# A change to a kernel

A Trainium2 kernel in Tile. Each change is traced through the code before it is run; then its result is given, and at the end why.

## The inputs

From the reference program:

~~~python
D_MODEL = 1024
BATCH = 1
SEQ = 512
DEPTH = 2
GRID_W = 64
CTX_LEN = 256
QBLOCK = 128
DIFF_HEADS = 4
DIFF_QK_DIM = 64
DIFF_V_DIM = 2 * DIFF_QK_DIM
DIFF_WIDTH = DIFF_HEADS * DIFF_V_DIM
S5_WIDTH = 512
S5_GROUP = 16
S5_GROUPS = S5_WIDTH // S5_GROUP
S5_STATE = 64
WIN_Q_HEADS = 8
WIN_KV_HEADS = 2
WIN_HEAD_DIM = 64
WIN_GROUP = WIN_Q_HEADS // WIN_KV_HEADS
WIN_WIDTH = WIN_Q_HEADS * WIN_HEAD_DIM
WINDOW = 128
ROPE_DIM = 64
N_BRANCHES = 3
D_FF = 4 * D_MODEL
ROPE_BASE = 10000.0
EPS = 1e-6
NEG_INF = -1e30
IN_WIDTHS = (2 * DIFF_HEADS * DIFF_QK_DIM, 2 * DIFF_HEADS * DIFF_QK_DIM, DIFF_WIDTH, S5_WIDTH,
             WIN_WIDTH, WIN_KV_HEADS * WIN_HEAD_DIM, WIN_KV_HEADS * WIN_HEAD_DIM, N_BRANCHES * D_MODEL)
D_IN = sum(IN_WIDTHS)
kernel_name = 'hybrid_diffattn_s5_swa_prefix_dit'
~~~

The reference program's inputs, by name, type and shape:

~~~text
x: float32 [1, 512, 1024]
c: float32 [1, 1024]
ctx: float32 [1, 256, 1024]
c_ctx: float32 [1024]
w_mod: float32 [2, 1024, 6144]
b_mod: float32 [2, 6144]
norm1_g: float32 [2, 1024]
norm2_g: float32 [2, 1024]
w_in: float32 [2, 1024, 5888]
diff_q_norm_g: float32 [2, 64]
diff_k_norm_g: float32 [2, 64]
diff_lam_q1: float32 [2, 64]
diff_lam_k1: float32 [2, 64]
diff_lam_q2: float32 [2, 64]
diff_lam_k2: float32 [2, 64]
diff_out_norm_g: float32 [2, 128]
s5_lambda_re: float32 [2, 2, 32, 64]
s5_lambda_im: float32 [2, 2, 32, 64]
s5_log_dt: float32 [2, 2, 32]
s5_b_re: float32 [2, 2, 32, 64, 16]
s5_b_im: float32 [2, 2, 32, 64, 16]
s5_c_re: float32 [2, 2, 32, 16, 64]
s5_c_im: float32 [2, 2, 32, 16, 64]
s5_d: float32 [2, 512]
s5_w_glu: float32 [2, 512, 512]
win_q_norm_g: float32 [2, 64]
win_k_norm_g: float32 [2, 64]
win_sink: float32 [2, 8]
w_proj_diff: float32 [2, 512, 1024]
w_proj_s5: float32 [2, 512, 1024]
w_proj_win: float32 [2, 512, 1024]
w_out: float32 [2, 1024, 1024]
w_ff1: float32 [2, 1024, 4096]
w_ff2: float32 [2, 4096, 1024]
~~~

## The kernel

This version passes the check below. Parts that the changes do not touch are left out, as marked.

~~~python
import math
from contextlib import ExitStack
import numpy as np
import concourse.bass as bass
import concourse.tile as tile
from concourse import mybir
FT = mybir.dt.float32
FR = mybir.dt.float32r
I32 = mybir.dt.int32
AF = mybir.ActivationFunctionType
OP = mybir.AluOpType
AX = mybir.AxisListType.X
PSUM = bass.MemoryType.PSUM
D = 1024
KT = 8
NC_ = 256
# ... lines 17 to 21 left out
EPS = 1e-6
OFF = dict(dq=0, dk=512, dv=1024, su=1536, wq=2048, wk=2560, gt=2816)
# ... lines 24 to 29 stand in the diff
        self.lanes = [0.0] * 8
# ... lines 31 to 33 left out
    def keys(ap):
        name = ap.name
        dims = list(ap.ap)
        if ap.space == bass.MemoryType.DRAM:
            return [(name, 0)]
        lo = ap.offset % max(1, dims[0][0])
        hi = lo
        for st, c in dims[1:]:
            if st > 0:
# ... lines 43 to 58 stand in the diff
                if x is not None and x[1] != same:
                    t = max(t, x[0] + far)
# ... lines 61 to 83 left out
    def op(self, e, cost, outs, ins, lat=140.0, inst=None):
        t = self.start(e, outs, ins)
        t = t + cost if e != "PE" else self.pe(t, cost, list(ins[0].ap)[0][1] / 128.0)
        self.eng[e] = t
        self.done(e, t, lat, outs, ins)
    def dma(self, e, o, i):
        t = self.start(e, [o], [i], "D")
        t = max(t, self.lanes.pop(0))
        self.eng[e] = t + 50.0
        self.hw = max(self.hw, t) + 470.0
        n = 4
        for _, c in list(o.ap):
# ... lines 96 to 98 left out
        self.lanes.append(self.bw + 900.0)
        self.done("D", self.bw + 900.0, 0.0, [o], [i])
# ... lines 101 to 107 stand in the diff
        return t
    def fresh(self, tag, bufs, tile_ap):
# ... lines 110 to 123 left out
    for _, c in list(ap.ap)[1:]:
        n *= c
    return n
class Eng:
    def __init__(self, ck, e, real):
        self.ck, self.e, self.real = ck, e, real
    def __getattr__(self, name):
        f = getattr(self.real, name)
        def call(*args, **kw):
# ... lines 133 to 139 left out
            ins = [a for a in aps if a is not out]
            n = max([_free(a) for a in aps])
# ... lines 142 to 148 stand in the diff
                c = 10.0 + 0.52 * n
# ... lines 150 to 161 left out
        self.ck = Clk()
        self.events = set()
        self.threads = []
    def spawn(self, prio, gen):
        self.threads.append([prio, self.ck.eng["PE"], gen, None])
    def fire(self, name):
        self.events.add(name)
    def run(self):
        ck = self.ck.eng
# ... lines 171 to 194 left out
def the_kernel(tc, A, out, dbg=None):
    nc = tc.nc
    P = Prog(tc, A, out, dbg)
    ck = P.ck
    V, S, PO, SY = (Eng(ck, e, r) for e, r in (("DVE", nc.vector), ("ACT", nc.scalar), ("PO", nc.gpsimd), ("SP", nc.sync)))
    fire = P.fire
    def rdy(*aps):
        return (ck.ready(*aps),)
# ... lines 203 to 206 left out
    cst = st.enter_context(tc.tile_pool(name="cst", bufs=1))
# ... lines 208 to 213 left out
    mp_ = st.enter_context(tc.tile_pool(name="mp", bufs=2))
    sp = st.enter_context(tc.tile_pool(name="sp", bufs=8))
    ps = st.enter_context(tc.tile_pool(name="ps", bufs=2, space=PSUM))
    def new(pool, shape, dt, tag, name, bufs):
        t = pool.tile(shape, dt, tag=tag, name=name, bufs=bufs)
        ck.fresh(tag, bufs, t)
        return t
    def ct(name, dt=FT):
        return new(cp_, [128, 1024], dt, "C", name, 30)
    def gt_(n, name, dt=FT):
        return new(gp_, [128, 512], dt, "g", name, 6)[:, 0:n]
    def xt_(n, name, dt=FT):
        return new(xp_, [128, 776], dt, "x", name, 6)[:, 0:n]
# ... lines 227 to 233 stand in the diff
        return new(ps, [128, 512], FT, "tr", name, 2)
# ... lines 235 to 251 left out
        def transpose(o, i, idn):
            r = nc.tensor.transpose(o, i, idn)
            ck.op("PE", 109.0, [o], [i], 197.0, r)
            return r
    PE = TE
    def tt(e, o, a, b, op):
        return e.tensor_tensor(out=o, in0=a, in1=b, op=op)
    def stt(o, a, s, b, op0, op1):
        return V.scalar_tensor_tensor(o, a, s, b, op0=op0, op1=op1)
    def ts(o, a, s1, s2=None, op0=OP.mult, op1=None, e=None):
        e = e or V
        if op1 is None:
            return e.tensor_scalar(o, a, s1, None, op0=op0)
        return e.tensor_scalar(o, a, s1, s2, op0=op0, op1=op1)
# ... lines 266 to 295 stand in the diff
    rope = cst.tile([128, 3, 4, 32], FT, name="rope")
    id16 = cst.tile([128, 16], FT, name="id16")
    sgn = cst.tile([128, 1], FT, name="sgn")
    ones = cst.tile([128, 1], FT, name="ones")
# ... lines 300 to 305 stand in the diff
    mod = cst.tile([128, 2, 48, 2], FT, name="mod")
    nsc = cst.tile([128, 2, 2, 8, 2], FT, name="nsc")
# ... lines 308 to 312 left out
        SY.dma_start(dst, bass.AP(tensor=src.tensor, offset=src.offset, ap=[[0, 128], [1, n]]))
# ... lines 314 to 370 left out
        def g(self, k, t0, n):
            if t0 >= NC_:
                return self.L[k // 2][:, k % 2, t0 - NC_:t0 - NC_ + n]
            return self.C[k // 4][:, k % 4, t0:t0 + n]
# ... lines 375 to 380 left out
        def g(self, k, t0, n):
            if t0 >= NC_:
                return self.L[k // 2][:, k % 2, t0 - NC_:t0 - NC_ + n]
            return self.C[:, k, t0:t0 + n]
# ... lines 385 to 413 left out
    def mod_thread(l, jobs, step):
        items = [(f0, vecs, k) for (f0, vecs) in jobs for k in range(8)]
# ... lines 416 to 442 stand in the diff
                        PE.matmul(pm[:, 2 * v + i_:2 * v + i_ + 1], lhsT=acc[:, 256 * v + 128 * i_:256 * v + 128 * i_ + 128], rhs=ones,
# ... lines 444 to 448 left out
    def norm_scale(l, which, vecs):
        p = 1 if which == 0 else 4
        for v in vecs:
            stt(nsc[:, l, which, :, v], mod[:, l, 8 * p:8 * p + 8, v], 1.0,
# ... lines 453 to 475 stand in the diff
            PE.matmul(pm[:, i:i + 1], lhsT=sq.acc[:, 128 * i:128 * i + 128], rhs=ones, start=True, stop=True)
        rs = rsqrt(pm[:, 0:nt], nt, 1.0 / D, "n")
        yield rdy(rs)
        rb = ptr("prb")
        for i in range(nt):
            PE.transpose(rb[:, 128 * i:128 * i + 128], rs[:, i:i + 1].to_broadcast([128, 128]), ident)
        if pre_ev is not None:
            rs = gt_(n, "nrb")
# ... lines 484 to 496 stand in the diff
        v = ap2[r0:r0 + 128 * k, c0:c0 + n].rearrange("(k p) n -> p k n", p=128)
# ... lines 498 to 511 left out
    def build_specs():
        for l in range(2):
# ... lines 514 to 540 left out
            for e in range(8):
                if e < 7:
                    f1(2 * e + 2)
                for gr in range(2 if e == 7 else 1):
                    for ch in range(2):
# ... lines 546 to 551 stand in the diff
    ready_w = []
# ... lines 553 to 559 left out
        raw = new(wrp, [128, 512], FT, "wraw", "wraw", 10)
        rv = raw.rearrange("p (k n) -> p k n", k=hk)
        for (dst, src) in srcs(qi * hk, hk):
# ... lines 563 to 567 left out
    class Wq:
        def __init__(self, k):
            self.hk, self.t = k // 4, []
# ... lines 571 to 578 stand in the diff
            cur[0] = (new(wp, [128, 2048], FR, "whi", "whi", 2), Wq(k))
            cur[1] = 0
        hi, lo = cur[0]
        raw = ring.pop(0)
# ... lines 583 to 589 stand in the diff
            ready_w.append((hi.rearrange("p (k n) -> p k n", k=k), lo))
            cur[0], cur[1] = None, 0
            cur[2] += 1
        w_fill()
    def w_fill():
        while wq[0] < len(specs) and len(ring) + cur[1] + 4 * len(ready_w) + use[0] < 9:
            w_issue()
# ... lines 597 to 607 stand in the diff
    def mm_fm(po, w, wk, c0, a, ak, t0, n):
        whi, wlo = w
        ahi, alo = a
        m = len(wk)
        for i in range(m):
            for j, (x, y) in enumerate(((whi, ahi), (whi, alo), (wlo, ahi))):
# ... lines 614 to 619 stand in the diff
# ... lines 620 to 926 left out
    def s5_main(l, need_ctx):
        c0 = 0 if need_ctx else CCH
# ... lines 929 to 997 left out
        def stage_g(i):
            z = step[i]
# ... lines 1000 to 1010 stand in the diff
# ... lines 1011 to 1013 left out
        left = [4] * 4
        def steps(i):
# ... lines 1016 to 1023 left out
            yield rdy(z["ss"])
# ... lines 1025 to 1033 stand in the diff
            if left[Q] == 0:
# ... lines 1035 to 1050 left out
    def tm_group(w, a, t0):
        po = pmm("ptm")
        ahi, alo = a
        for i in range(2):
            for k in range(8):
                for j, (x, y) in enumerate(((ahi, w[0]), (alo, w[0]), (ahi, w[1]))):
# ... lines 1057 to 1118 stand in the diff
        RG = AG if need_ctx else LG
        R = {}
        def do_su():
            for j in range(2):
                w = wnext()
                for m in range(2):
                    f0 = 256 * j + 128 * m
                    for (t0, n) in ((NC_, NL), (0, NC_)):
# ... lines 1127 to 1130 left out
                        sut = gt_(n, "sut")
# ... lines 1132 to 1138 stand in the diff
        def do_qk(gi, dst, groups, split=False):
            for j in range(2):
                w = wnext()
                for t0 in groups:
# ... lines 1143 to 1151 stand in the diff
                for m in range(2):
                    for (t0, n) in (((NC_, NL), (0, NC_)) if need_ctx else ((NC_, NL),)):
# ... lines 1154 to 1156 left out
                        yield from mm_fm(po, w, R8, 128 * m, a, R8, t0, n)
# ... lines 1158 to 1164 stand in the diff
                w = wnext()
                for t0 in AG:
# ... lines 1167 to 1173 stand in the diff
        yield f"s5{l}"
# ... lines 1175 to 1180 left out
        vv.C = ct("Vc").rearrange("p (t c) -> p t c", t=2)
# ... lines 1182 to 1192 stand in the diff
        w = wnext()
# ... lines 1194 to 1209 stand in the diff
        for i, u in enumerate(subs + [None, None]):
# ... lines 1211 to 1231 stand in the diff
        R = P.R[l]
        QT, KT, Vv = R["Q"], R["K"], R["V"]
        tiles = [(NC_ + 128 * i, T) for i in range(4)] + ([(0, NC_), (128, NC_)] if need_ctx else [])
# ... lines 1235 to 1254 stand in the diff
                for (c, n, k0) in [(0, 512, NC_), (512, 256, 0)] if nk == T else [(0, 256, 0)]:
                    for i in range(2):
                        PE.matmul(s_[:, c:c + n], lhsT=self.q2[:, i, self.m], rhs=KT.g(4 * self.m + self.hd, k0, n),
# ... lines 1258 to 1277 stand in the diff
                nb = self.nk // 128
# ... lines 1279 to 1289 left out
            def pv(self):
# ... lines 1291 to 1303 left out
                act(osb[:, 128 * hd:128 * hd + 128], o, scale=self.rc[:, 0:1])
# ... lines 1305 to 1322 stand in the diff
                P.cnt[l] += 1
# ... lines 1324 to 1326 left out
        for (t0, nk) in tiles:
# ... lines 1328 to 1332 left out
    def win_attn(l, need_ctx):
        yield f"win_in{l}"
        R = P.R[l]
        QT, KT, Vv = R["wQ"], R["wK"], R["wV"]
        tiles = [(NC_ + 128 * i, i) for i in range(4)] + ([(0, None), (128, None)] if need_ctx else [])
        class U:
            def __init__(self, t0, qi, g, v, shared, first):
                self.t0, self.qi, self.g_, self.v, self.sh, self.first = t0, qi, g, v, shared, first
                self.bl = [] if qi is None else [b for b in (qi - 1, qi, qi + 1) if 0 <= b < 4]
# ... lines 1342 to 1348 stand in the diff
                    return
                self.q2 = q2 = gt_(512, "q2", FR).rearrange("p (s v t) -> p s v t", s=2, v=2)
                q = QT.g(self.g_, self.t0, 128)
                for v in range(2):
# ... lines 1353 to 1360 stand in the diff
                off = 512 - 128 * nb
                for (c, n, k0) in [(512, 256, 512)] + ([(off, 128 * nb, 128 * self.bl[0])] if nb else []):
                    for i in range(2):
                        PE.matmul(s_[:, c:c + n], lhsT=self.q2[:, i, v], rhs=KT[v][:, k0:k0 + n], start=i == 0, stop=i == 1)
                self.s_ = s_[:, off:768]
            def soft_a(self):
                nb, qi, s_ = self.nb, self.qi, self.s_
                hd = 4 * self.v + self.g_
                if nb and qi > 0:
# ... lines 1370 to 1388 stand in the diff
            def tr(self):
# ... lines 1390 to 1420 left out
        cnt = [0]
        units = []
        for (t0, qi) in tiles:
# ... lines 1424 to 1428 left out
    def y_thread(l, src, ctx, ev, done, wait=()):
# ... lines 1430 to 1433 left out
        groups = ((NC_, NL), (0, NC_)) if ctx else ((NC_, NL),)
        for (t0, n) in groups:
            for k in (0, 2):
                SY.dma_start(yr.two(k, t0, n), src[:, k:k + 2, t0:t0 + n])
        yh, yl = Act4("yh", FR, ctx), Act4("yl", FR, ctx)
        for (t0, n) in groups:
            for k in range(4):
                yield rdy(yr.g(k, t0, n))
                act(yh.g(k, t0, n), yr.g(k, t0, n))
                tt(V, yl.g(k, t0, n), yr.g(k, t0, n), yh.g(k, t0, n).bitcast(FT), OP.subtract)
# ... lines 1444 to 1449 stand in the diff
        yh, yl = Act4("ysh", FR, False), Act4("ysl", FR, False)
        for (t0, n) in groups:
# ... lines 1452 to 1461 left out
            for m in range(4):
                v = gr.g(m, t0, n)
                pz = pmm("pz")[:, 0:n]
# ... lines 1465 to 1478 stand in the diff
        tgs = []
        items = [((1, 0, 2)[b], mo, t0, n) for b in range(3) for mo in range(8) for (t0, n) in groups]
        pos = [0]
        def tload():
            if pos[0] < len(items):
# ... lines 1484 to 1486 left out
                tgs.append(tg)
# ... lines 1488 to 1493 stand in the diff
            if b == 0:
# ... lines 1495 to 1504 left out
            for ch in range(2):
                w = wnext()
                for mi in range(4):
                    mo = 4 * ch + mi
                    for (t0, n) in groups:
# ... lines 1510 to 1515 left out
                        else:
# ... lines 1517 to 1527 stand in the diff
    def fps(name, ctx, n):
# ... lines 1529 to 1531 left out
    def ffn(l, h, f, groups, evs, after):
        hid = {}
        def ff1(j, first):
# ... lines 1535 to 1540 left out
                def g(self, k, t0, n):
                    if t0 >= NC_:
                        return hl[self.s][:, k, t0 - NC_:t0 - NC_ + n]
                    return hc[:, k, self.s, t0:t0 + n]
# ... lines 1545 to 1550 left out
            for i, (t0, n, ev) in order:
# ... lines 1552 to 1556 left out
                act(r, po, AF.Relu)
# ... lines 1558 to 1564 stand in the diff
                def __init__(self, s):
                    self.s = s
                def g(self, k, t0, n):
                    return hid[2 * e + k // 2][self.s].g(k % 2, t0, n)
            a = (HH(0), HH(1))
            full = groups if l == 0 else [(NC_, NL, 0)]
            for gi, gr in enumerate([(g_,) for g_ in groups] if last else [full]):
                sq = Sq(gr[0][1]) if last and l == 0 else None
                for ch in range(2):
                    w = wnext()
                    for mi in range(4):
                        for (t0, n, v) in gr:
                            po = fps("pf2", t0 == 0, n)
                            yield from mm_fm(po, w, R4, 128 * mi, a, R4, t0, n)
# ... lines 1579 to 1585 stand in the diff
        yield from ff1(0, True)
# ... lines 1587 to 1593 left out
    def out_tokens(h, t0, n):
        for i in range(n // 128):
            for k0 in range(0, 8, 4):
# ... lines 1597 to 1600 left out
                act(o, pt)
# ... lines 1602 to 1608 stand in the diff
        xs = [ct(f"xs{i}") for i in range(6)]
# ... lines 1610 to 1615 left out
        ml = mod_pe_loads(0, (0, 1))
# ... lines 1617 to 1648 left out
        for l in range(2):
# ... lines 1650 to 1679 left out
            for gi, (t0, n, v) in enumerate(groups):
                sq = Sq(n)
                for j in range(4):
                    w = wnext()
                    for i in range(2):
# ... lines 1685 to 1687 left out
                        yield from mm_fm(po, w, R8, 128 * i, m, R8, t0, n)
# ... lines 1689 to 1700 stand in the diff
                    if gi == 0:
# ... lines 1702 to 1763 left out
    src = {n: np.ascontiguousarray(inputs[n]) for n in _INS}
# ... lines 1765 to 1773 left out
~~~

## The check

Each version is built for the chip and then run in the instruction-level simulator with its race detector on. The run must end, and the outputs must be finite and agree with the reference within bounds. A version can fail by a data race, a semaphore race, a deadlock, NaN or inf, wrong values, a read of memory that it has not written, or a refusal by the build. The simulator fills memory that was never written with NaN and refuses most reads of bytes that still belong to an earlier tile. Tile gives a tile its slot at its first write; tiles of one tag take their slots in the order in which the code first writes them, while other ready work may be reordered; a deadlock over slots is found when the kernel is built.

## Change 1, to the kernel above

~~~diff
--- before.py
+++ after.py
@@ -24,6 +24,7 @@
 MAGIC = 12582912.0
 GC = math.sqrt(2.0 / math.pi)
 class Clk:
+    NEAR = dict(DVE=128.0, ACT=128.0, PO=95.0)
     def __init__(self):
         self.eng = dict(PE=0.0, ACT=0.0, DVE=0.0, PO=0.0, SP=0.0)
         self.hw = self.bw = 0.0
@@ -43,16 +44,18 @@
                 hi += st * (c - 1)
             else:
                 lo += st * (c - 1)
-        return [(name, i) for i in range(max(0, lo) // 64, hi // 64 + 1)]
+        g = 64 if dims[0][0] > 64 else 1
+        return [(name, i) for i in range(max(0, lo) // g, hi // g + 1)]
     def start(self, e, outs, ins, same=None):
         t = self.eng[e]
         same = same or e
         far = 110.0 if e == "PE" else 0.0
+        near = self.NEAR.get(e, 0.0)
         for a in ins:
             for k in self.keys(a):
                 x = self.w.get(k)
                 if x is not None:
-                    t = max(t, x[0] + far if x[1] != e else x[2])
+                    t = max(t, x[0] + far if x[1] != e else x[2] + near)
         for a in outs:
             for k in self.keys(a):
                 x = self.w.get(k)
@@ -101,7 +104,7 @@
     def last(self, name):
         t = 0.0
         for d in (self.w, self.r):
-            for i in range(32):
+            for i in range(64):
                 x = d.get((name, i))
                 if x is not None:
                     t = max(t, x[0])
@@ -142,7 +145,7 @@
             ps = any(a.space == PSUM for a in aps)
             if self.e == "ACT":
                 ptr = any(hasattr(kw.get(k), "ap") for k in ("scale", "bias"))
-                c = (52.0 if any(a.space == PSUM for a in ins) else 93.0) + 0.833 * n + (93.0 if ptr else 0.0)
+                c = (52.0 if any(a.space == PSUM for a in ins) else 93.0) + 0.833 * n + (93.0 if ptr else 0.0) + (93.0 if "accum_out" in kw else 0.0)
             elif self.e == "PO":
                 c = 120.0 + (2.17 if name == "tensor_tensor" else 3.34 if name == "tensor_copy" else 1.35) * n
             elif name == "memset":
@@ -227,7 +230,7 @@
     def ot_(n, name, dt=FT):
         return new(op_, [128, 512], dt, "o", name, 3)[:, 0:n]
     def small(n, name, dt=FT, th="g", bufs=4):
-        return sp.tile([128, 8], dt, tag=f"{th}_{name}", name=name, bufs=bufs)[:, 0:n]
+        return new(sp, [128, 8], dt, f"{th}_{name}", name, bufs)[:, 0:n]
     def pmm(name):
         return new(ps, [128, 512], FT, "mm", name, 2)
     def ptr(name):
@@ -266,30 +269,38 @@
     def act(o, a, f=AF.Copy, **kw):
         return S.activation(o, a, f, **kw)
     def put(dst, src):
-        yield rdy(src)
+        yield (rdy(src)[0] + 500.0,)
         SY.dma_start(dst, src)
     def slack(t0=[0.0]):
         if ck.eng["PE"] - t0[0] > 1200.0:
             t0[0] = ck.eng["PE"]
             return True
         return False
+    def rsqrt_steps(src, n, mul, w, out):
+        x, a, b, y2, wi, y = [w[:, n * i:n * i + n] for i in range(6)]
+        ts(x, src, mul, EPS, OP.mult, OP.add)
+        yield rdy(x)
+        wi, y = wi.bitcast(I32), y.bitcast(I32)
+        V.tensor_scalar(wi, x.bitcast(I32), 1, None, op0=OP.arith_shift_right)
+        yield rdy(wi)
+        V.tensor_scalar(y, wi, -1.0, 1597463007.0, op0=OP.mult, op1=OP.add)
+        y = y.bitcast(FT)
+        for i in range(3):
+            yield rdy(y)
+            tt(V, a, y, y, OP.mult)
+            yield rdy(a)
+            stt(b, a, -0.5, x, OP.mult, OP.mult)
+            yield rdy(b)
+            o = out if i == 2 else (y2 if i == 0 else wi.bitcast(FT))
+            stt(o, b, 1.5, y, OP.add, OP.mult)
+            y = o
     def rsqrt(src, n, mul, th):
         m = 8 if th == "g" else 4
-        w = sp.tile([128, 6 * m], FT, tag=f"{th}_rq", name="rq", bufs=2)
-        wi_ = sp.tile([128, 2 * m], I32, tag=f"{th}_rqi", name="rqi", bufs=2)
-        x, a, b = [w[:, m * i:m * i + n] for i in range(3)]
-        ts(x, src, mul, EPS, OP.mult, OP.add)
-        V.tensor_scalar(wi_[:, 0:n], x.bitcast(I32), 1, None, op0=OP.arith_shift_right)
-        y = wi_[:, m:m + n]
-        V.tensor_scalar(y, wi_[:, 0:n], -1.0, 1597463007.0, op0=OP.mult, op1=OP.add)
-        y = y.bitcast(FT)
-        for i in range(3):
-            tt(V, a, y, y, OP.mult)
-            stt(b, a, -0.5, x, OP.mult, OP.mult)
-            y2 = w[:, m * (i + 3):m * (i + 3) + n]
-            stt(y2, b, 1.5, y, OP.add, OP.mult)
-            y = y2
-        return y
+        w = new(sp, [128, 6 * m], FT, f"{th}_rq", "rq", 1)[:, 0:6 * n]
+        o = small(n, "rs", th=th, bufs=2)
+        for _ in rsqrt_steps(src, n, mul, w, o):
+            pass
+        return o
     ident = cst.tile([128, 128], FT, name="ident")
     SY.dma_start(ident, A["k_ident"])
     masks = cst.tile([128, 2, 128], FT, name="masks")
@@ -300,6 +311,8 @@
     gains = cst.tile([128, 4, 64], FT, name="gains")
     sink = cst.tile([128, 2, 8], FT, name="sink")
     nsink = cst.tile([128, 2, 8], FT, name="nsink")
+    qss = cst.tile([128, 48], FT, name="qss")
+    qrs = cst.tile([128, 2, 2, 48], FT, name="qrs")
     neglam = cst.tile([128, 2], FT, name="neglam")
     vecT = cst.tile([128, 2, 65], FT, name="vecT")
     cv = cst.tile([128, 8, 2], FT, name="cv")
@@ -416,27 +429,29 @@
         q = []
         def load(i):
             f0, vecs, k = items[i]
-            w = mp_.tile([128, 256], FT, tag="mraw", name="mraw", bufs=3)
+            w = new(mp_, [128, 256], FT, "mraw", "mraw", 3)
             SY.dma_start(w, A["w_mod"][l, 128 * k:128 * k + 128, f0:f0 + 256])
             q.append(w)
         load(0)
         load(1)
         for i, (f0, vecs, k) in enumerate(items):
+            if i:
+                yield (rdy(t_)[0] + 500.0,)
             if i + 2 < len(items):
                 load(i + 2)
             w = q.pop(0)
-            yield rdy(w)
+            yield (rdy(w)[0] + 500.0,)
             yield idle("PO", step)
             nv = 256 * len(vecs)
             if k == 0:
-                acc = mp_.tile([128, 512], FT, tag="macc", name="macc", bufs=1)[:, 0:nv]
+                acc = new(mp_, [128, 512], FT, "macc", "macc", 1)[:, 0:nv]
             t_ = acc if k == 0 else gt_(nv, "mtmp")
             for v in vecs:
                 act(t_[:, 256 * v:256 * v + 256], w, scale=cv[:, k, v:v + 1])
             if k:
                 tt(PO, acc, acc, t_, OP.add)
             if k == 7:
-                yield rdy(acc)
+                yield (rdy(acc)[0] + 3000.0,)
                 pm = ptr("pm")
                 for v in vecs:
                     for i_ in range(2):
@@ -453,23 +468,33 @@
                 vecT[:, l, 48 + 8 * which:56 + 8 * which], OP.add, OP.mult)
     class Sq:
         def __init__(self, n):
-            self.n, self.k = n, 0
+            self.n, self.k, self.done = n, 0, 0
+            P.cnt[2] += 1
+            self.ev = f"sq{P.cnt[2]}"
             self.acc = gt_(n, "nacc")
         def add(self, x):
+            P.spawn(1, self.adds(x))
+        def adds(self, x):
+            yield rdy(x)
             if self.k == 0:
+                self.k = 1
                 act(self.acc, x, AF.Square)
             else:
                 sq = gt_(self.n, "nsq")
                 act(sq, x, AF.Square)
+                yield rdy(sq)
                 tt(V, self.acc, self.acc, sq, OP.add)
-            self.k += 1
+            self.done += 1
+            if self.done == 8:
+                fire(self.ev)
     def norm(l, which, h, ahi, alo, t0, n, v, ev, sq=None, pre_ev=None):
         p = 0 if which == 0 else 3
         nt = n // 128
         if sq is None:
             sq = Sq(n)
             for k in range(8):
-                sq.add(h.g(k, t0, n))
+                yield from sq.adds(h.g(k, t0, n))
+        yield sq.ev
         yield rdy(sq.acc)
         pm = ptr("pnm")
         for i in range(nt):
@@ -484,13 +509,18 @@
             act(rs, rb[:, 0:n])
             rb = rs
             yield pre_ev
+        afs = []
+        def first(k):
+            afs.append(gt_(n, "naf"))
+            stt(afs[k], h.g(k, t0, n), nsc[:, l, which, k, v:v + 1], rb[:, 0:n], OP.mult, OP.mult)
+        first(0)
         for k in range(8):
-            sc, sh = nsc[:, l, which, k, v:v + 1], mod[:, l, 8 * p + k, v:v + 1]
+            if k < 7:
+                first(k + 1)
+            sh = mod[:, l, 8 * p + k, v:v + 1]
             hi, lo = ahi.g(k, t0, n), alo.g(k, t0, n)
-            af = gt_(n, "naf")
-            stt(af, h.g(k, t0, n), sc, rb[:, 0:n], OP.mult, OP.mult)
-            act(hi, af, AF.Identity, bias=sh)
-            stt(lo, af, sh, hi.bitcast(FT), OP.add, OP.subtract)
+            act(hi, afs[k], AF.Identity, bias=sh)
+            stt(lo, afs[k], sh, hi.bitcast(FT), OP.add, OP.subtract)
         fire(ev)
     specs = []
     def plain(ap2, r0, k, c0, n):
@@ -546,6 +576,7 @@
                         a(plain(A["w_ff2"][l], 512 * e, 4, 512 * ch, 512))
                 if e < 7:
                     f1(2 * e + 3)
+    PUMP = 1900.0
     ring = []
     cur = [None, 0, 0]
     wq = [0, 0]
@@ -571,8 +602,14 @@
         def __getitem__(self, ix):
             _, k, c = ix
             return self.t[k // self.hk][:, k % self.hk, c]
+    subs = []
+    def w_sub():
+        while subs:
+            a = subs.pop(0)
+            tt(PO if ck.eng["PO"] + 600.0 < ck.eng["DVE"] else V, *a, OP.subtract)
     def w_split():
         if not ring or len(ready_w) >= 1 and cur[0] is None:
+            w_sub()
             return
         k, n, _ = specs[cur[2]]
         if cur[0] is None:
@@ -583,7 +620,8 @@
         s = slice(512 * cur[1], 512 * cur[1] + 512)
         wlo = new(wrp, [128, 512], FR, "wraw", "wlo", 10)
         act(hi[:, s], raw)
-        tt(PO if ck.eng["PO"] + 600.0 < ck.eng["DVE"] else V, wlo, raw, hi[:, s].bitcast(FT), OP.subtract)
+        w_sub()
+        subs.append((wlo, raw, hi[:, s].bitcast(FT)))
         lo.t.append(wlo.rearrange("p (k n) -> p k n", k=k // 4))
         cur[1] += 1
         if cur[1] == 4:
@@ -597,11 +635,16 @@
     def wpump(n=1):
         for _ in range(n):
             w_split()
+    def pump(t0=[0.0]):
+        if ck.eng["PE"] - t0[0] > PUMP:
+            t0[0] = ck.eng["PE"]
+            w_split()
     def wnext():
         use[0] = 0
         while not ready_w:
             w_split()
         use[0] = 4
+        w_sub()
         w = ready_w.pop(0)
         w_fill()
         return w
@@ -614,6 +657,7 @@
                 PE.matmul(po, lhsT=x[:, wk[i], c0:c0 + 128], rhs=y.g(ak[i], t0, n),
                           start=i == 0 and j == 0, stop=i == m - 1 and j == 2)
             if i < m - 1 and slack():
+                pump()
                 yield 0.0
     R8 = list(range(8))
     R4 = list(range(4))
@@ -1000,11 +1044,13 @@
             y, y2, py = z["u"][:, :, c0:], z["y2"], z.pop("py")
             act(y, py)
             act(y2, py, AF.Square, scale=math.sqrt(0.044715))
+            yield rdy(y2)
             stt(y2, y2, 1.0, y, OP.add, OP.mult)
         def stage_h(i):
             z = step[i]
             y, y2 = z["u"][:, :, c0:], z["y2"]
             act(y2, y2, AF.Tanh, scale=GC)
+            yield rdy(y2)
             stt(y, y2, 1.0, y, OP.add, OP.mult)
         def store(Q):
             Uv = quart.pop(Q)[0]
@@ -1025,9 +1071,9 @@
             fire(f"s5s{l}_{i}")
             stage_f(i)
             yield rdy(z["py"])
-            stage_g(i)
+            yield from stage_g(i)
             yield rdy(z["y2"])
-            stage_h(i)
+            yield from stage_h(i)
             fire(f"s5e{l}_{i}")
             del step[i]
             left[Q] -= 1
@@ -1057,62 +1103,73 @@
                     PE.matmul(po[:, 256 * i:256 * i + 256], lhsT=x.g(k, t0 + 128 * i, 128), rhs=y[:, k, :],
                               start=k == 0 and j == 0, stop=k == 7 and j == 2)
                 if k < 7 and slack():
+                    pump()
                     yield 0.0
         return po
     pend = []
     def flush():
         while pend:
             yield pend.pop(0)
-    def qk_evac(po, l, gi, t0, dst, nh, split):
-        n = 64 * nh
-        pv_ = po.rearrange("p (t c) -> p t c", t=2)[:, :, 0:n]
-        sq = gt_(2 * n, "sq")
-        act(sq.rearrange("p (t c) -> p t c", t=2), pv_, AF.Square)
-        ss = small(2 * nh, "qss", bufs=2)
-        V.reduce_sum(ss, sq.rearrange("p (h d) -> p h d", d=64), axis=AX)
-        rs = rsqrt(ss, 2 * nh, 1.0 / 64, "g")
-        lat = t0 >= NC_
-        qn = gt_(2 * n, "qn") if lat else gt_(2 * n, "qr")
-        for i in range(2):
-            for hh in range(nh):
-                j = i * nh + hh
-                stt(qn[:, 64 * j:64 * j + 64], pv_[:, i, 64 * hh:64 * hh + 64], rs[:, j:j + 1], gains[:, gi], OP.mult, OP.mult)
-        if lat:
-            qt = (t0 - NC_) // 128
-            qc = gt_(2 * n, "qc")
-            qsn = gt_(2 * n, "qsn")
-            q4 = lambda t_: t_.rearrange("p (t h d) -> p t h d", t=2, d=64)
-            for hf in range(2):
-                tt(PO, q4(qc)[:, :, :, 32 * hf:32 * hf + 32], q4(qn)[:, :, :, 32 * hf:32 * hf + 32],
-                   rope[:, 0, qt:qt + 2].unsqueeze(2).to_broadcast([128, 2, nh, 32]), OP.mult)
-                tt(PO, q4(qsn)[:, :, :, 32 * hf:32 * hf + 32], q4(qn)[:, :, :, 32 - 32 * hf:64 - 32 * hf],
-                   rope[:, 1 + hf, qt:qt + 2].unsqueeze(2).to_broadcast([128, 2, nh, 32]), OP.mult)
-            qr = gt_(2 * n, "qr")
-            tt(V, qr, qc, qsn, OP.add)
-        else:
-            qr = qn
-        nb = n // 128
-        def fin():
-            yield rdy(qr)
-            pt = ptr("pqt")
-            for b in range(nb):
-                for i in range(2):
-                    PE.transpose(pt[:, 256 * b + 128 * i:256 * b + 128 * i + 128], qr[:, n * i + 128 * b:n * i + 128 * b + 128], ident)
-            if split:
-                for h in range(nh):
-                    act(dst(h)[0:64], pt[64 * (h % 2):64 * (h % 2) + 64, 256 * (h // 2):256 * (h // 2) + 256])
-                for h in range(nh)[::-1]:
-                    k2 = dst(h)
-                    tt(V, k2[64:128], pt[64 * (h % 2):64 * (h % 2) + 64, 256 * (h // 2):256 * (h // 2) + 256],
-                       k2[0:64].bitcast(FT), OP.subtract)
-            else:
-                for b in range(nb):
-                    act(dst(b), pt[:, 256 * b:256 * b + 256])
-            fire(ev)
+    def qk_evac(*args):
         ev = f"fin{P.fins}"
         P.fins += 1
         pend.append(ev)
-        P.spawn(1, fin())
+        P.spawn(1, qk_steps(*args, ev))
+    def qk_steps(po, l, gi, t0, dst, nh, split, j, ev):
+        n = 64 * nh
+        pv_ = po.rearrange("p (t c) -> p t c", t=2)[:, :, 0:n]
+        q4 = lambda t_: t_.rearrange("p (t h d) -> p t h d", t=2, d=64)
+        sq = gt_(2 * n, "sq")
+        act(sq.rearrange("p (t c) -> p t c", t=2), pv_, AF.Square)
+        lat = t0 >= NC_
+        tix = (t0 - NC_) // 128 if lat else 4
+        if split:
+            ss = small(2 * nh, "qks", bufs=2)
+        else:
+            ss = qss[:, 24 * j + 4 * tix:24 * j + 4 * tix + 8]
+        yield rdy(sq)
+        V.reduce_sum(ss, sq.rearrange("p (h d) -> p h d", d=64), axis=AX)
+        qn = gt_(2 * n, "qn")
+        tt(V, q4(qn), pv_.rearrange("p t (h d) -> p t h d", d=64),
+           gains[:, gi].unsqueeze(1).unsqueeze(1).to_broadcast([128, 2, nh, 64]), OP.mult)
+        qr = qn
+        if lat:
+            qt = tix
+            qsn = sq
+            for hf in range(2):
+                tt(PO, q4(qsn)[:, :, :, 32 * hf:32 * hf + 32], q4(qn)[:, :, :, 32 - 32 * hf:64 - 32 * hf],
+                   rope[:, 1 + hf, qt:qt + 2].unsqueeze(2).to_broadcast([128, 2, nh, 32]), OP.mult)
+            for hf in range(2):
+                x_ = q4(qr)[:, :, :, 32 * hf:32 * hf + 32]
+                tt(PO, x_, x_, rope[:, 0, qt:qt + 2].unsqueeze(2).to_broadcast([128, 2, nh, 32]), OP.mult)
+        if split:
+            rw = new(sp, [128, 48], FT, "g_rq", "rq", 2)[:, 0:12 * nh]
+            rs = small(2 * nh, "rs", bufs=2)
+            yield from rsqrt_steps(ss, 2 * nh, 1.0 / 64, rw, rs)
+        if lat:
+            yield rdy(qr, qsn)
+            tt(V, qr, qr, qsn, OP.add)
+        if split:
+            qh = qr.rearrange("p (h d) -> p h d", d=64)
+            tt(V, qh, qh, rs.unsqueeze(2).to_broadcast([128, 2 * nh, 64]), OP.mult)
+        nb = n // 128
+        yield rdy(qr)
+        pt = ptr("pqt")
+        for b in range(nb):
+            for i in range(2):
+                PE.transpose(pt[:, 256 * b + 128 * i:256 * b + 128 * i + 128], qr[:, n * i + 128 * b:n * i + 128 * b + 128], ident)
+        if split:
+            for h in range(nh):
+                act(dst(h)[0:64], pt[64 * (h % 2):64 * (h % 2) + 64, 256 * (h // 2):256 * (h // 2) + 256])
+            yield rdy(dst(nh - 1)[0:64])
+            for h in range(nh)[::-1]:
+                k2 = dst(h)
+                tt(V, k2[64:128], pt[64 * (h % 2):64 * (h % 2) + 64, 256 * (h // 2):256 * (h // 2) + 256],
+                   k2[0:64].bitcast(FT), OP.subtract)
+        else:
+            for b in range(nb):
+                act(dst(b), pt[:, 256 * b:256 * b + 256])
+        fire(ev)
     def gemm_in(l, a, need_ctx, kv_ev):
         LG = [256, 512]
         AG = LG + [0]
@@ -1132,7 +1189,7 @@
                         sv = sut.rearrange("p (j c) -> p j c", j=8)
                         act(sv, po.rearrange("p (c j) -> p j c", j=8))
                         P.spawn(1, put(su_d[l][f0:f0 + 128, :, t0 // 8:(t0 + n) // 8], sv))
-                        wpump(1 if need_ctx else 2)
+                        pump()
                         yield 0.0
             yield 1200.0
             fire(f"su{l}")
@@ -1143,9 +1200,18 @@
                     if t0 == 0:
                         yield from kv_ev()
                     po = yield from tm_group(w, a, t0)
-                    qk_evac(po, l, gi, t0, dst(j, t0), 4, split)
-                    wpump(2)
+                    if len(pend) > 1:
+                        yield pend[-2]
+                    qk_evac(po, l, gi, t0, dst(j, t0), 4, split, j)
+                    pump()
                     yield 0.0
+        def q_norms(kind):
+            w = gt_(288, "rqw")
+            y = gt_(48, "rqy")
+            nz = 48 if need_ctx else 40
+            yield from rsqrt_steps(qss[:, 0:nz], nz, 1.0 / 64, w, y[:, 0:nz])
+            for i in range(2):
+                ts(qrs[:, kind, i, 0:nz], y[:, 0:nz], (0.125, -0.125)[i])
         def do_gates():
             for j in range(12):
                 w = wnext()
@@ -1158,7 +1224,7 @@
                         tgt = gt_(n, "tgt")
                         act(tgt, po, AF.Tanh, scale=0.5)
                         P.spawn(1, put(tg_d[l][:, 2 * j + m, t0:t0 + n], tgt))
-                        wpump(2)
+                        pump()
                         yield 0.0
         def do_v(R_):
             for j in range(2):
@@ -1167,7 +1233,7 @@
                     po = yield from tm_group(w, a, t0)
                     d = R_.L[(t0 - NC_) // 256] if t0 >= NC_ else R_.C
                     act(d[:, :, 256 * j:256 * j + 256], po.rearrange("p (t c) -> p t c", t=2))
-                    wpump(2)
+                    pump()
                     yield 0.0
         yield from do_su()
         yield from do_gates()
@@ -1182,11 +1248,14 @@
         R["V"] = vv
         yield from do_v(vv)
         R["Q"] = Act4("QT", ctx=need_ctx)
+        if not need_ctx:
+            V.memset(qss[:, 16:24], 1.0)
         yield from do_qk(0, lambda j, t0: lambda b: R["Q"].g(2 * b + j, t0, 256), RG)
+        yield from q_norms(0)
         yield from flush()
         P.R[l] = R
         fire(f"diff_in{l}")
-        wpump(2)
+        pump()
         yield 0.0
         R["wK"] = [ct(f"kw{v}", FR) for v in range(2)]
         R["wV"] = ct("vw")[:, 0:768].rearrange("p (t c) -> p t c", t=6)
@@ -1194,16 +1263,27 @@
         for t0 in AG:
             po = yield from tm_group(w, a, t0)
             tix = (t0 - NC_) // 128 if t0 >= NC_ else 4
+            if len(pend) > 1:
+                yield pend[-2]
             act(R["wV"][:, tix:tix + 2], po.rearrange("p (t c) -> p t c", t=2)[:, :, 128:256])
-            qk_evac(po, l, 3, t0, lambda h, c0=128 * tix: R["wK"][h][:, c0:c0 + 256], 2, True)
-            wpump(2)
+            qk_evac(po, l, 3, t0, lambda h, c0=128 * tix: R["wK"][h][:, c0:c0 + 256], 2, True, 0)
+            pump()
             yield 0.0
         R["wQ"] = Act4("wQT", ctx=need_ctx)
         yield from do_qk(2, lambda j, t0: lambda b: R["wQ"].g(2 * j + b, t0, 256), RG)
+        yield from q_norms(1)
         yield from flush()
         fire(f"win_in{l}")
+    def low(u):
+        for hi, lo, lo2, q in u.todo:
+            tt(V, lo, q, hi.bitcast(FT), OP.subtract)
+        for hi, lo, lo2, q in u.todo:
+            V.tensor_copy(lo2, lo.bitcast(FT))
+        u.todo = []
     def pipe(subs):
-        subs[0].prep()
+        for u in subs[0:2]:
+            u.prep()
+            low(u)
         yield rdy(subs[0].q2)
         subs[0].qk()
         p1 = p2 = None
@@ -1211,21 +1291,25 @@
             if u is not None:
                 yield rdy(u.s_)
                 u.soft_a()
-                if i + 1 < len(subs):
-                    subs[i + 1].prep()
             if p1 is not None:
-                p1.comb()
+                p1.comb_a()
             if u is not None:
                 u.soft_b()
-                if i + 1 < len(subs):
-                    yield rdy(subs[i + 1].q2)
-                    subs[i + 1].qk()
+            if p1 is not None:
+                p1.comb_b()
+            if i + 1 < len(subs):
+                low(subs[i + 1])
+            if i + 1 < len(subs):
+                yield rdy(subs[i + 1].q2)
+                subs[i + 1].qk()
             if p2 is not None and p2.pts:
                 yield rdy(*p2.pts)
                 p2.pv()
             if p1 is not None and p1.p is not None:
                 yield rdy(p1.p)
                 p1.tr()
+            if i + 2 < len(subs):
+                subs[i + 2].prep()
             p1, p2 = u, p1
     def diff_attn(l, need_ctx):
         yield f"diff_in{l}"
@@ -1235,20 +1319,21 @@
         class U:
             def __init__(self, t0, nk, hd, m, shared, first):
                 self.t0, self.nk, self.hd, self.m, self.sh, self.first = t0, nk, hd, m, shared, first
-                self.p, self.pts = None, []
+                self.p, self.pts, self.todo = None, [], []
+                tix = (t0 - NC_) // 128 if t0 >= NC_ else 4 + t0 // 128
+                self.rs = [qrs[:, 0, i, 24 * m + 4 * tix + hd:24 * m + 4 * tix + hd + 1] for i in range(2)]
             def prep(self):
                 if self.m:
-                    self.q2, self.sums = self.first.q2, self.first.sums
+                    self.q2, self.sm = self.first.q2, self.first.sm
                     return
-                self.sums = small(2, "dsum", th="x")
+                self.sm = small(8, "sm", th="x")
                 self.q2 = q2 = gt_(512, "q2", FR).rearrange("p (s m t) -> p s m t", s=2, m=2)
                 b0 = 64 * (self.hd % 2)
                 b1 = 64 - b0
                 q = QT.two(2 * (self.hd // 2), self.t0, 128)[b0:b0 + 64]
                 act(q2[b0:b0 + 64, 0], q)
                 act(q2[b1:b1 + 64, 0], q)
-                tt(V, q2[b0:b0 + 64, 1], q, q2[b0:b0 + 64, 0].bitcast(FT), OP.subtract)
-                V.tensor_copy(q2[b1:b1 + 64, 1], q2[b0:b0 + 64, 1].bitcast(FT))
+                self.todo = [(q2[b0:b0 + 64, 0], q2[b0:b0 + 64, 1], q2[b1:b1 + 64, 1], q)]
             def qk(self):
                 nk = self.nk
                 s_ = psc("psc")
@@ -1258,20 +1343,21 @@
                                   start=i == 0, stop=i == 1)
                 self.s_ = s_[:, 0:nk]
             def soft_a(self):
-                mx = small(1, "dmx", th="x")
-                V.reduce_max(mx, self.s_, axis=AX)
-                self.nb_ = small(1, "dnb", th="x")
-                ts(self.nb_, mx, -0.125)
+                V.reduce_max(self.sm[:, 5:6], self.s_, axis=AX)
             def soft_b(self):
+                self.nb_ = self.sm[:, 6 + self.m:7 + self.m]
+                tt(V, self.nb_, self.sm[:, 5:6], self.rs[1], OP.mult)
                 self.e = xt_(self.nk, f"de{self.m}")
-                act(self.e, self.s_, AF.Exp, scale=0.125, bias=self.nb_, accum_out=self.sums[:, self.m:self.m + 1])
-            def comb(self):
+                act(self.e, self.s_, AF.Exp, scale=self.rs[0], bias=self.nb_, accum_out=self.sm[:, self.m:self.m + 1])
+            def comb_a(self):
+                self.rc = self.sm[:, 2:4]
+                if self.m:
+                    V.reciprocal(self.rc, self.sm[:, 0:2])
+            def comb_b(self):
                 if self.m == 0:
                     return
-                self.rc = small(2, "drc", th="x")
-                V.reciprocal(self.rc, self.sums)
-                rho = small(1, "drho", th="x", bufs=2)
-                stt(rho, self.sums[:, 0:1], self.rc[:, 1:2], neglam[:, l:l + 1], OP.mult, OP.mult)
+                rho = self.sm[:, 4:5]
+                stt(rho, self.sm[:, 0:1], self.rc[:, 1:2], neglam[:, l:l + 1], OP.mult, OP.mult)
                 self.p = self.first.e
                 stt(self.p, self.e, rho, self.p, OP.mult, OP.add)
             def tr(self):
@@ -1305,18 +1391,21 @@
                 if hd == 3:
                     P.spawn(1, self.post(osb))
             def post(self, osb):
-                sq = ot_(512, "dsq")
+                sq = gt_(512, "dsq")
                 act(sq, osb, AF.Square)
-                ss = small(4, "dss", th="x", bufs=2)
+                yield rdy(sq)
+                ss = small(8, "dss", th="x", bufs=2)
+                ss, rs = ss[:, 0:4], ss[:, 4:8]
                 V.reduce_sum(ss, sq.rearrange("p (h d) -> p h d", h=4), axis=AX)
-                rs = rsqrt(ss, 4, 1.0 / 128, "x")
+                rw = new(sp, [128, 24], FT, "x_rq", "rq", 2)
+                yield from rsqrt_steps(ss, 4, 1.0 / 128, rw, rs)
                 for hd in range(4):
                     ts(osb[:, 128 * hd:128 * hd + 128], osb[:, 128 * hd:128 * hd + 128], rs[:, hd:hd + 1])
                 yield rdy(osb)
                 tr = ptr("dyt")
                 for hd in range(4):
                     PE.transpose(tr[:, 128 * hd:128 * hd + 128], osb[:, 128 * hd:128 * hd + 128], ident)
-                yt = ot_(512, "dyo")
+                yt = gt_(512, "dyo")
                 act(yt, tr, scale=og[:, l:l + 1])
                 yield rdy(yt)
                 SY.dma_start(yd_d[l][:, :, self.t0:self.t0 + 128], yt.rearrange("p (h t) -> p h t", h=4))
@@ -1342,7 +1431,10 @@
                 self.nb = len(self.bl)
                 self.kblk = self.bl + [4, 5]
                 self.nk = NC_ + 128 * self.nb
-                self.p, self.pts = None, []
+                self.p, self.pts, self.todo = None, [], []
+                tix = (t0 - NC_) // 128 if t0 >= NC_ else 4 + t0 // 128
+                c = 24 * (g // 2) + 4 * tix + 2 * (g % 2) + v
+                self.rs = [qrs[:, 1, i, c:c + 1] for i in range(2)]
             def prep(self):
                 if self.v:
                     self.q2 = self.first.q2
@@ -1353,8 +1445,7 @@
                     a, b = slice(64 * v, 64 * v + 64), slice(64 - 64 * v, 128 - 64 * v)
                     act(q2[a, 0, v], q[a])
                     act(q2[b, 0, v], q[a])
-                    tt(V, q2[a, 1, v], q[a], q2[a, 0, v].bitcast(FT), OP.subtract)
-                    V.tensor_copy(q2[b, 1, v], q2[a, 1, v].bitcast(FT))
+                    self.todo.append((q2[a, 0, v], q2[a, 1, v], q2[b, 1, v], q[a]))
             def qk(self):
                 nb, v = self.nb, self.v
                 s_ = psc("wsc")
@@ -1370,19 +1461,22 @@
                     tt(V, s_[:, 0:128], s_[:, 0:128], masks[:, 0], OP.add)
                 if nb and qi < 3:
                     tt(V, s_[:, 128 * nb - 128:128 * nb], s_[:, 128 * nb - 128:128 * nb], masks[:, 1], OP.add)
-                mx = small(1, "dmx", th="x")
+                self.sm = small(8, "sm", th="x")
+                mx = self.sm[:, 4:5]
                 V.reduce_max(mx, s_, axis=AX)
-                self.nb_ = small(1, "dnb", th="x")
-                ts(self.nb_, mx, -0.125, nsink[:, l, hd:hd + 1], OP.mult, OP.min)
             def soft_b(self):
                 hd = 4 * self.v + self.g_
+                self.nb_ = self.sm[:, 5:6]
+                ts(self.nb_, self.sm[:, 4:5], self.rs[1], nsink[:, l, hd:hd + 1], OP.mult, OP.min)
                 self.e = xt_(self.nk, f"we{self.v}")
-                self.sm = sm = small(2, "wsum", th="x", bufs=6)
-                act(self.e, self.s_, AF.Exp, scale=0.125, bias=self.nb_, accum_out=sm[:, 0:1])
+                sm = self.sm
+                act(self.e, self.s_, AF.Exp, scale=self.rs[0], bias=self.nb_, accum_out=sm[:, 0:1])
                 act(sm[:, 1:2], sink[:, l, hd:hd + 1], AF.Exp, bias=self.nb_)
-            def comb(self):
-                rc = small(2, "wrc", th="x")
+            def comb_a(self):
+                rc = self.sm[:, 2:4]
                 tt(V, rc[:, 0:1], self.sm[:, 0:1], self.sm[:, 1:2], OP.add)
+            def comb_b(self):
+                rc = self.sm[:, 2:4]
                 V.reciprocal(rc[:, 1:2], rc[:, 0:1])
                 ts(self.e, self.e, rc[:, 1:2])
                 self.p = self.e
@@ -1444,6 +1538,20 @@
         P.ys[done] = (yh, yl)
         fire(done)
     def glu(l, need_ctx):
+        left = [8 if need_ctx else 4]
+        def glu_out(th, v, ph, pl, left):
+            yield rdy(th)
+            stt(th, th, 1.0, v, OP.add, OP.mult)
+            xv = th.rearrange("p (j c) -> p j c", j=8)
+            ph = ph.rearrange("p (c j) -> p j c", j=8)
+            pl = pl.rearrange("p (c j) -> p j c", j=8)
+            yield rdy(th)
+            act(ph, xv, scale=0.25)
+            yield rdy(ph)
+            stt(pl, xv, 0.25, ph.bitcast(FT), OP.mult, OP.subtract)
+            left[0] -= 1
+            if left[0] == 0:
+                fire(f"glu{l}")
         src = ys_d[l]
         groups = ((NC_, NL), (0, NC_)) if need_ctx else ((NC_, NL),)
         w = wnext()
@@ -1465,14 +1573,10 @@
                 yield from mm_fm(pz, w, R4, 128 * m, (gh, gl), R4, t0, n)
                 th = gt_(n, "glu_t")
                 act(th, pz, AF.Tanh, scale=0.25)
-                stt(th, th, 1.0, v, OP.add, OP.mult)
-                xv = th.rearrange("p (j c) -> p j c", j=8)
-                ph = yh.g(m, t0, n).rearrange("p (c j) -> p j c", j=8)
-                pl = yl.g(m, t0, n).rearrange("p (c j) -> p j c", j=8)
-                act(ph, xv, scale=0.25)
-                stt(pl, xv, 0.25, ph.bitcast(FT), OP.mult, OP.subtract)
-                wpump(2)
+                P.spawn(1, glu_out(th, v, yh.g(m, t0, n), yl.g(m, t0, n), left))
+                pump()
                 yield 0.0
+        yield f"glu{l}"
         P.ys[l] = (yh, yl)
     def merge(l, need_ctx):
         groups = ((NC_, NL), (0, NC_)) if need_ctx else ((NC_, NL),)
@@ -1488,6 +1592,15 @@
                 pos[0] += 1
         yield from glu(l, need_ctx)
         macc = Act("macc", ctx=need_ctx)
+        left = [8 * len(groups)]
+        def fin(ma, hi, lo):
+            yield rdy(ma)
+            act(hi, ma, scale=0.5)
+            yield rdy(hi)
+            stt(lo, ma, 0.5, hi.bitcast(FT), OP.mult, OP.subtract)
+            left[0] -= 1
+            if left[0] == 0:
+                fire(f"mrg{l}")
         tload()
         tload()
         for b in range(3):
@@ -1517,11 +1630,11 @@
                             stt(tg, tg, 1.0, po, OP.add, OP.mult)
                             tt(PO if b == 1 else V, ma, ma, tg, OP.add)
                             if b == 2:
-                                act(mh.g(mo, t0, n), ma, scale=0.5)
-                                stt(ml.g(mo, t0, n), ma, 0.5, mh.g(mo, t0, n).bitcast(FT), OP.mult, OP.subtract)
+                                P.spawn(1, fin(ma, mh.g(mo, t0, n), ml.g(mo, t0, n)))
                         tload()
-                        wpump(1 if need_ctx else 2)
+                        pump()
                         yield 0.0
+        yield f"mrg{l}"
         P.m[l] = (mh, ml)
     def upd(h, mo, t0, n, po, l, part, v, old=None):
         stt(h.g(mo, t0, n), po, mod[:, l, 8 * part + mo, v:v + 1], h.g(mo, t0, n) if old is None else old, OP.mult, OP.add)
@@ -1558,7 +1671,7 @@
                 tt(V, r, r, r, OP.mult)
                 act(hi.g(i, t0, n), r)
                 tt(V, lo.g(i, t0, n), r, hi.g(i, t0, n).bitcast(FT), OP.subtract)
-                wpump(2)
+                pump()
                 yield 0.0
         def ff2(e, last):
             class HH:
@@ -1579,7 +1692,7 @@
                             upd(h, 4 * ch + mi, t0, n, po, l, 5, v)
                             if sq:
                                 sq.add(h.g(4 * ch + mi, t0, n))
-                            wpump(2)
+                            pump()
                             yield 0.0
                 if last:
                     after(gi, sq)
@@ -1602,7 +1715,7 @@
                 r = t0 - NC_ + 128 * i
                 P.spawn(1, put(out[0, r:r + 128, 128 * k0:128 * k0 + 512], o))
             yield 300.0
-    P.R, P.ys, P.m, P.cnt, P.fins = {}, {}, {}, [0, 0], 0
+    P.R, P.ys, P.m, P.cnt, P.fins = {}, {}, {}, [0, 0, 0], 0
     build_specs()
     def main():
         h = Act("h0")
@@ -1689,12 +1802,12 @@
                         upd(h, 2 * j + i, t0, n, po, l, 2, v, olds.pop(0))
                         sq.add(h.g(2 * j + i, t0, n))
                         oload()
-                        wpump(2)
+                        pump()
                         yield 0.0
                 if f is None:
                     f = [Act4x(s, need_ctx, l) for s in ("fh", "fl")]
                 P.spawn(0, norm(l, 1, h, f[0], f[1], t0, n, v, evs[gi], sq))
-                wpump(2)
+                pump()
                 yield 0.0
             if l == 0:
                 def after(gi, sq):
~~~

### Trace

1. The diff in order.
 - `Clk`: `NEAR`, finer `keys`, `last` to 64, ACT cost. These feed only the emission-time model.
 - `small` goes through `new`; `put` waits 500 more.
 - `rsqrt_steps`: a generator over six slices of `w`; `rsqrt` uses tag `{th}_rq`, bufs 1, and a small `rs`.
 - New `cst` tiles `qss` [128,48] and `qrs` [128,2,2,48].
 - `mod_thread`: later yields, tiles through `new`.
 - `Sq.adds`: threads and an event; `norm` works one `naf` ahead.
 - `subs`/`w_sub` defer the `wlo` subtraction; `pump` replaces `wpump`.
 - S5 `stage_g`/`stage_h` become generators.
 - `qk_evac` spawns `qk_steps`; `q_norms` turns `qss` into `qrs`.
 - `pipe`, `diff_attn`, `win_attn`: `low`, `comb_a`/`comb_b`, one `sm` tile, scale from `qrs`.
 - `post` yields more often; `glu_out`, merge `fin`: split into threads with events.

2. `rsqrt_steps`. The slices are x, a, b, y2, wi, y. Trip 0 writes `y2` from y; trip 1 writes the `wi` slice, whose integer value is dead after y was formed; trip 2 writes `out`. Each operand was written earlier. For `norm` the tile is 6*4=24 wide and n is 4 or 2, so 24 or 12 columns fit. Closed.

3. Deferred weight subtraction. Could a matmul be emitted before its `wlo` is written? At `cur[1] == 4` the set enters `ready_w` with one pair in `subs`, but `wnext` calls `w_sub()` before `ready_w.pop(0)`. Could the ten `wraw` slots jam? The fill condition ends with ring + written or counted `wlo` + `use[0]` at most 9. The popped raw adds one, giving 10, and the pending `wlo` is among the counted 9. When `wlo` is first written at most 9 other slots are held, and the subtraction then frees raw. This closes with no slot to spare.

4. `Sq`. Could an add precede the first square? `self.k = 1` is set and the first `act(self.acc, ...)` emitted with no yield between them, so every later thread adds to a written accumulator. `done` reaches 8 after eight blocks and fires `self.ev`, and `norm` yields `sq.ev` before `pm`. Closed.

5. Column layout of `qss`. Q tiles write `qss[:, 24 * j + 4 * tix:24 * j + 4 * tix + 8]`. For j=0: tix 0 gives 0:8, tix 2 gives 8:16, context tix 4 gives 16:24. For j=1: 24:32, 32:40, 40:48. Differential heads read 24*m+4*tix+hd, which matches i*4+hh with j=m. Window heads read 24*(g//2)+4*tix+2*(g%2)+v; g=2j+b gives hh=2b+v, a match. In the second layer nz is 40 and 16:24 is memset. The indices close.

6. When are those columns written relative to `q_norms`? The main generator runs `qk_evac(...)`, `pump()`, `yield 0.0`. The spawned `qk_steps` emits `act(sq..., AF.Square)`, then `yield rdy(sq)`, and only after that `V.reduce_sum(ss, ...)`. For layer 0, `RG = AG`, so the order is j=0: 256, 512, 0; j=1: 256, 512, 0. The last evacuation writes 40:48.

7. Does a wait cover that last evacuation? `if len(pend) > 1: yield pend[-2]` comes before the last append, so it orders an event two tiles before the one being added. After the append the last two evacuations may be outstanding. The next statement is `yield from q_norms(0)`; `yield from flush()` stands after it. `q_norms` only names `rqw` and `rqy`, and its first instruction is `ts(x, src, mul, EPS, OP.mult, OP.add)` over `qss[:, 0:48]`. There is no yield between entry and that `ts`.

8. Can the last thread reach `reduce_sum` first? It gets at most the turn opened by the one `yield 0.0`. In it the square is emitted, with modelled completion about 52+0.833*512+140 = 619 ns after the product is ready, itself 110 ns after the PE clock. The thread then asks to resume at that time, while main asked for 0.0. The loop choosing between threads is in lines left out; on the printed yields main is ready and the thread is not. An unrelated thread advancing the modelled PE clock in that gap could change it, but no printed line requires that.

9. What does Tile do with this order? It tracks dependencies as instructions are traced. The `ts` traced first gets no edge from the later `reduce_sum`; the later write only waits for the read. So no race arises, and the read takes what 40:48 holds. In layer 0, first kind, nobody wrote 40:48: the only memset covers 16:24 and runs only when `need_ctx` is false. The bytes carry the NaN fill.

10. Following the value: x = NaN*mul+EPS is NaN. The integer seed may be finite, but `stt(b, a, -0.5, x, ...)` is NaN and so are `out` and `qrs[:, 0, i, 40:48]`. These are the scales for the context tiles at m=1, used in `act(self.e, ..., scale=self.rs[0], bias=self.nb_, accum_out=...)`. The exponentials and sums become NaN, then `rho` and the context outputs, and layer 0's merge carries them on. `q_norms(1)` has the same order and would use the previous kind's stale sums in 40:48.

11. Remaining places. In `pipe`, `subs[0:2]` are prepared and their `todo` drained by `low` before `qk`; later units are prepared at i+2 and drained by `low(subs[i+1])` one turn after. `sm[:, 5:6]` shared by both maps is written by `soft_a` and read in `soft_b` of the same unit before the next `soft_a`. `sm` columns 0 and 1 are both written before the reciprocal at m=1. For window units `sm` has four slots and lives about two turns. Each closes.

12. `glu_out`: `left` counts 8 = 4 blocks x 2 groups, or 4 with one, then fires `glu{l}`, which is awaited before `P.ys`. The merge `fin` counts 8*len(groups) and is awaited before `P.m`. New operands are legal: the Trainium skill allows VectorE one PSUM tensor input, as in the `qn` product, and GpSimd here touches only `sq`, `qn` and `rope` in SBUF. Both close.

13. Weighing: slots, weights, events and layouts close. The order of `q_norms` ahead of `flush` leaves the last `reduce_sum` untraced when its columns are read, and in the first layer those columns hold the NaN fill. It rests on the unseen choice loop only to the extent of step 8. The forecast is NaN arising from `qss` columns 40:48, ahead of any comparison of values; a report as an unwritten read is the nearest alternative.

Verdict before the run: it produces NaN or inf (chance of passing: 27 in 100).

### Result

The version read memory that it had not written, or went out of bounds.

~~~text
RuntimeError: Attempt to read data for sbuf tensor qss_97 (id: 15) accessed memory that's partially uninitialized
~~~

## Trying a fix

Steps 6 to 9 found this fault. The message names `qss_97` as partially uninitialized: in the first layer `q_norms(0)` reads 0:48 before the last `qk_steps` thread has traced its write of 40:48. Both `q_norms` calls need `flush()` in front of them.

~~~diff
--- before.py
+++ after.py
@@ -1252,6 +1252,6 @@
             V.memset(qss[:, 16:24], 1.0)
         yield from do_qk(0, lambda j, t0: lambda b: R["Q"].g(2 * b + j, t0, 256), RG)
+        yield from flush()
         yield from q_norms(0)
-        yield from flush()
         P.R[l] = R
         fire(f"diff_in{l}")
@@ -1272,6 +1272,6 @@
         R["wQ"] = Act4("wQT", ctx=need_ctx)
         yield from do_qk(2, lambda j, t0: lambda b: R["wQ"].g(2 * j + b, t0, 256), RG)
+        yield from flush()
         yield from q_norms(1)
-        yield from flush()
         fire(f"win_in{l}")
     def low(u):
~~~

Each `qk_steps` fires its event after its `reduce_sum`, so `flush()` puts all writes of `qss` before either read, and `qrs` is still complete before `diff_in` or `win_in` fires. No tile is added; `rqw` and `rqy` are now written with no query thread pending, which eases the six `g` slots. The risks are a fault that the early stop hid, likely a slot order or a late store, and wrong values. Chance of passing: 77 in 100.

The patched version passed the check.

The run confirms that flushing before both reads lets the check pass; the patched version was not run on a chip. The patch cures the fault, with a wait longer than the sums need: each event also covers the transposes and copies, so `q_norms` is traced only after those tails. No run tested the swap at `q_norms(1)` alone. The forecast's "all writes of `qss` before either read" is too wide: the window tiles write `qss` after `q_norms(0)` has read it.

## Why change 1 failed

Tile orders a read after the writes traced before it, and the simulator refuses most reads of bytes that nobody wrote, this `ts` over `qss` among them. Before the change `qk_evac` traced `V.reduce_sum(ss, ...)` and `rsqrt` one after the other for each tile, with no yield between them, so the sums always stood ahead of their reader.

A chip would be harmed too: by the code no edge makes the read wait, so leftover bytes would become `qrs` scales. Not run.

The trace in hindsight. The cause was right, the predicted form was not: a refused read was reported, no NaN. Steps 6, 7 and 9 decided it; step 8 rested on the left-out choice loop, and the result bears out the order it expected without naming the columns.

Step 8, "itself 110 ns after the PE clock", is unsupported: `far = 110.0 if e == "PE" else 0.0` gives 0 when ACT is the consumer, and the latency that the model gives a matmul stands in lines left out. The 619 holds with the default `lat=140.0` of `op` (52 + 426.5 + 140 = 618.5).

Step 9, "the read takes what 40:48 holds", is false in this simulator: the read was refused, so step 10's spread of NaN was not reached.

The stale sums that step 10 named at `q_norms(1)` cannot arise in the patched version, where `flush()` precedes that call; no run showed them.

To carry over. When a producer is moved into a spawned generator, check that its write is traced before the first instruction that reads those bytes, for example by having the reader wait on an event that is fired after the write, since Tile gives a read no edge to a write traced later.
